# Hybrid differential attention and gated convolution layer step with cache outputs

A Trainium2 kernel in Tile, and a series of changes to it. Each change is traced through the code, then its result is given.

The kernel processes 2048 prompt tokens, 16 meta tokens and 32 sample tokens in four passes `p` of 512 prompt columns (the first also takes the 48 meta and sample columns) over four heads `h`. `w_load` and `x_load` split weights and inputs into high and low F32R halves, `proj` accumulates three TensorE products of them in a PSUM bank, and the `ev_*` functions evacuate it on VectorE, with further steps on ScalarE and GpSimd. `unit_a` builds keys, values, queries and gates, reloading earlier keys and values from the DRAM tiles `ksd` and `vd`; `attend` forms two score sets, their softmax difference and the product with the values, and `unit_c` does the convolution part. Results go to `cat` and `cat_s`, and `out_first` and `out_rest` multiply them by the two column halves of `w_out`, add the residual and normalise. Every SBUF and PSUM tile takes a slot of its pool tag, and semaphores generated from the tile accesses order writers, readers and slot reuse.

## The inputs

The reference program's inputs, by name, type and shape:

~~~text
x_prompt: float32 [1, 2048, 1024]
x_sample: float32 [1, 32, 1024]
cache_k: float32 [1, 1, 528, 4, 128]
cache_v: float32 [1, 1, 528, 4, 128]
state_conv: float32 [1, 1, 2, 512]
meta_tokens: float32 [16, 1024]
rel_bias: float32 [32, 4]
norm_g: float32 [1, 1024]
w_in: float32 [1, 1024, 4096]
conv_w: float32 [1, 3, 512]
lambda_q1: float32 [1, 64]
lambda_k1: float32 [1, 64]
lambda_q2: float32 [1, 64]
lambda_k2: float32 [1, 64]
subln_g: float32 [1, 128]
w_out: float32 [1, 1024, 1024]
final_g: float32 [1024]
~~~

## The kernel

This version passes the check below.

~~~python
import math
from contextlib import ExitStack
import numpy as np
import concourse.bass as bass
import concourse.tile as tile
from concourse import mybir
from concourse.masks import make_identity
from concourse._compat import with_exitstack
F32 = mybir.dt.float32
F32R = mybir.dt.float32r
AF = mybir.ActivationFunctionType
ALU = mybir.AluOpType
AX = mybir.AxisListType
P = 128
D = 1024
KT = D // P
SEQ = 2048
NS = 32
NM = 16
NX = NS + NM
PAST = 512
H = 4
NK = NM + SEQ
QT = 512
NQ = SEQ // QT
EPS = 1e-6
NEG = -1e30
BIG = 3e38
WIN = 256
LV = WIN + P - 1
NP = (12, 6)
XB = 6
CQ, CK, CV, CZ, CB, CC, CU, CG = range(0, 32, 4)
def rel_bucket(rel):
    n = np.abs(rel)
    nf = np.maximum(n, 1).astype(np.float32)
    large = 8 + (np.log(nf / np.float32(8)) / np.float32(math.log(16.0)) * np.float32(8)).astype(np.int32)
    return np.where(rel > 0, 16, 0) + np.where(n < 8, n, np.minimum(large, 15))
@with_exitstack
def hybrid_step(ctx: ExitStack, tc: tile.TileContext, x, xT, ckT, cv, scT, rel_bias, norm_g, w_in,
                conv_w, lam_in, subln_g, w_out, final_g, ohd,
                y_p, y_s, kT_p, v_p, cT_p, kT_s, v_s, cT_s):
    nc = tc.nc
    pool = lambda name, bufs, **kw: ctx.enter_context(tc.tile_pool(name=name, bufs=bufs, **kw))
    const = pool("const", 1)
    xp = pool("xp", 1)
    wp = pool("wp", 2)
    kv = pool("kv", 1)
    pp = pool("pp", 1)
    gp = pool("gp", 8)
    rp = pool("rp", 4)
    op = pool("op", 3)
    ap = pool("ap", 2)
    sm = pool("sm", 3)
    one = pool("one", 1)
    dram = pool("dram", 1, space=bass.MemoryType.DRAM)
    ps_j = pool("ps_j", 2, space=bass.MemoryType.PSUM)
    ps_s = pool("ps_s", 3, space=bass.MemoryType.PSUM)
    ps_t = pool("ps_t", 2, space=bass.MemoryType.PSUM)
    ps_o = pool("ps_o", 1, space=bass.MemoryType.PSUM)
    V, S, G, T = nc.vector, nc.scalar, nc.gpsimd, nc.tensor
    S.preload_act_table_set("natural_log_exp_and_others")
    f32 = lambda a: a.bitcast(F32) if a.dtype == F32R else a
    dma = lambda out, in_: nc.sync.dma_start(f32(out), f32(in_))
    g_tile = lambda n=564: gp.tile([P, 564], F32, tag="g", name="g")[:, :n]
    o_tile = lambda n=QT: op.tile([P, QT], F32, tag="o", name="o")[:, :n]
    r_tile = lambda n=560: rp.tile([P, 560], F32R, tag="r", name="r")[:, :n]
    ident = const.tile([P, P], F32, name="ident")
    make_identity(nc, ident)
    ones = const.tile([P, P], F32, name="ones")
    V.memset(ones, 1.0)
    ones_r = const.tile([P, P], F32R, name="ones_r")
    V.tensor_copy(ones_r, ones)
    ng = const.tile([P, KT], F32, name="ng")
    dma(ng, norm_g.rearrange("o (k p) -> p (o k)", p=P))
    cw = const.tile([P, 3, 4], F32, name="cw")
    g2 = const.tile([P, 1], F32, name="g2")
    hist = const.tile([P, 4, 2], F32, name="hist")
    V.memset(hist, 0.0)
    scs = const.tile([P, 4, 2], F32, name="scs")
    am = [const.tile([96, 256], F32R, name=f"am{i}", tag=f"am{i}") for i in range(2)]
    ms = [const.tile([96, P], F32R, name=f"ms{i}", tag=f"ms{i}") for i in range(H)]
    for t_ in am + ms:
        V.memset(f32(t_), 0.0)
    xh, xl = {}, {}
    rbs = {}
    def x_stats(p):
        ssq = sm.tile([P, 8], F32, tag="ssq", name="ssq", bufs=1)
        for j in range(8):
            xr = one.tile([P, QT], F32, tag="xt", name="xr", bufs=XB)
            r0 = NX + QT * p + P * (j // 2)
            dma(xr, x[r0:r0 + P, 512 * (j % 2):512 * (j % 2) + 512])
            S.activation(xr, xr, AF.Square, accum_out=ssq[:, j:j + 1])
        ssp, var, r, w = (sm.tile([P, 4], F32, tag=f"x{i}", name=f"x{i}", bufs=1) for i in range(4))
        V.tensor_reduce(ssp, ssq.rearrange("p (t i) -> p t i", i=2), op=ALU.add, axis=AX.X)
        rsqrt(r, ssp, var, w, 1.0 / D)
        return r
    def x_rms(p, r):
        rb = one.tile([P, NX + QT], F32, tag="rb", name="rb")
        pb = ps_j.tile([P, 512], F32, tag="pj", name="pb")
        dg = one.tile([P, QT], F32, tag="xt", name="dg", bufs=XB)
        with tc.high_priority():
            V.tensor_tensor(by_tile(dg), ident.unsqueeze(1).broadcast_to([P, 4, P]),
                            r.unsqueeze(2).broadcast_to([P, 4, P]), op=ALU.mult)
            T.matmul(pb, lhsT=ones, rhs=dg, start=True, stop=True)
            S.copy(rb[:, :QT], pb)
        rbs[p] = rb
    sqt = lambda n: rp.tile([P, 560], F32, tag="r", name="sq")[:, :n]
    def x_load(p):
        c0 = 0 if p == 0 else NX + QT * p
        tw = NX + QT if p == 0 else QT
        if p == 0:
            acc = [None, None]
        for k in range(KT):
            xt = g_tile(tw) if p == 0 else one.tile([P, QT], F32, tag="xt", name="xt", bufs=XB)
            dma(xt, xT[P * k:P * (k + 1), c0:c0 + tw])
            xh[k] = xp.tile([P, NX + QT], F32R, tag=f"xh{k}", name=f"xh{k}")
            xl[k] = xp.tile([P, NX + QT], F32R, tag=f"xl{k}", name=f"xl{k}")
            with tc.high_priority():
                S.activation(xh[k][:, :tw], xt, AF.Copy, scale=ng[:, k:k + 1])
                V.scalar_tensor_tensor(xl[k][:, :tw], xt, ng[:, k:k + 1], f32(xh[k][:, :tw]),
                                       op0=ALU.mult, op1=ALU.subtract)
            if p == 0:
                i = (1, 0, 1, 0, 1, 0, 0, 0)[k]
                sq = sqt(tw)
                (G.tensor_tensor(sq, xt, xt, op=ALU.mult) if i else S.activation(sq, xt, AF.Square))
                if acc[i] is None:
                    acc[i] = sq
                else:
                    (G if i else V).tensor_tensor(acc[i], acc[i], sq, op=ALU.add)
        if p == 0:
            rb = one.tile([P, NX + QT], F32, tag="rb", name="rb")
            for i in range(2):
                c = slice(280 * i, 280 * (i + 1))
                var, w = (pp.tile([P, 512], F32, tag="p1", name="xv", bufs=NP[1])[:, :280] for _ in range(2))
                ps = ps_t.tile([P, 2, 256], F32, tag="pt", name="pss").rearrange("p a b -> p (a b)")[:, :280]
                parts = [a[:, c] for a in acc if a is not None]
                for j, a in enumerate(parts):
                    T.matmul(ps, lhsT=ones, rhs=a, start=(j == 0), stop=(j == len(parts) - 1))
                with tc.high_priority():
                    rsqrt(rb[:, c], ps, var, w, 1.0 / D)
            rbs[0] = rb
    def rsqrt(r, ssum, var, w, scale):
        V.tensor_scalar(var, ssum, scale, EPS, op0=ALU.mult, op1=ALU.add)
        S.activation(r, var, AF.Ln)
        S.activation(r, r, AF.Exp, scale=-0.5)
        V.tensor_tensor(w, r, r, op=ALU.mult)
        V.tensor_tensor(w, w, var, op=ALU.mult)
        V.tensor_scalar(w, w, -0.5, 1.5, op0=ALU.mult, op1=ALU.add)
        V.tensor_tensor(r, r, w, op=ALU.mult)
    def softplus_neg(out, z):
        V.tensor_scalar(out, z, -1.0, 40.0, op0=ALU.mult, op1=ALU.min)
        S.activation(out, out, AF.Exp)
        S.activation(out, out, AF.Ln, bias=1.0)
        V.scalar_tensor_tensor(out, z, -1.0, out, op0=ALU.mult, op1=ALU.max)
    pre = {}
    def w_load(col, p):
        wr = wp.tile([P, KT, P], F32, tag="wraw", name="wr")
        dma(wr, w_in[col])
        w2 = []
        for i in range(2):
            wh = wp.tile([P, KT // 2, P], F32R, tag="wh", name="wh", bufs=4)
            wl = wp.tile([P, KT // 2, P], F32R, tag="wl", name="wl", bufs=4)
            wi = wr[:, KT // 2 * i:KT // 2 * (i + 1)]
            S.copy(wh, wi)
            (V if (col in (CK, CV) if p == 0 else col in (CQ, CZ)) else G).tensor_tensor(wl, wi, f32(wh), op=ALU.subtract)
            w2.append((wh, wl))
        return w2
    def proj(col, p, evac):
        w2 = pre.pop((col, p), None) or w_load(col, p)
        if p > 0:
            blks = [(0, QT)]
        elif col < CK or CZ <= col < CC or col >= CG:
            blks = [(NM, 288), (288, 560)]
        else:
            blks = [(0, 280), (280, 560)]
        for b0, b1 in blks:
            if p == 0 and col == CV:
                ps = ps_s.tile([P, 512], F32, tag="s", name="pj")[:, :b1 - b0]
            else:
                ps = ps_j.tile([P, 512], F32, tag="pj", name="pj")[:, :b1 - b0]
            for k in range(KT):
                wh, wl = w2[k // 4]
                for i, (a, b) in enumerate(((wh, xh), (wh, xl), (wl, xh))):
                    T.matmul(ps, lhsT=a[:, k % 4], rhs=b[k][:, b0:b1],
                             start=(k == 0 and i == 0), stop=(k == KT - 1 and i == 2))
            evac(ps, b0, b1)
    ksd = [dram.tile([2, P, NK], F32, name=f"ksd{h}", tag=f"ksd{h}") for h in range(H)]
    vd = [dram.tile([2, P, 16, P], F32, name=f"vd{h}", tag=f"vd{h}") for h in range(H)]
    cat = [dram.tile([P, 4, KT, P], F32, name=f"cat{p}", tag=f"cat{p}") for p in range(NQ)]
    cat_s = dram.tile([P, KT, NS], F32, name="cat_s")
    by_tile = lambda a: a.rearrange("p (t c) -> p t c", c=P)
    sig_l = {}
    def unit_a(h, p):
        tw = NX + QT if p == 0 else QT
        f0 = NM if p == 0 else 0
        smp = slice(tw - NS, tw)
        k0 = 0 if p == 0 else NM + QT * p
        kn = f0 + QT
        st = {}
        k32, kh, kl = g_tile(tw), r_tile(tw), r_tile(tw)
        def ev_k(ps, b0, b1):
            V.tensor_tensor(k32[:, b0:b1], ps, rbs[p][:, b0:b1], op=ALU.mult)
            S.copy(kh[:, b0:b1], k32[:, b0:b1])
            G.tensor_tensor(kl[:, b0:b1], k32[:, b0:b1], f32(kh[:, b0:b1]), op=ALU.subtract)
        proj(CK + h, p, ev_k)
        dma(kT_p[h, :, k0:k0 + kn], k32[:, :kn])
        ks = [kv.tile([P, NK], F32R, tag=f"ks{i}", name=f"ks{i}") for i in range(2)]
        for i, src in enumerate((kh, kl)):
            if p > 0:
                dma(ks[i][:, :k0], ksd[h][i, :, :k0])
            dma(ks[i][:, k0:k0 + kn], src[:, :kn])
        if p < NQ - 1:
            for i, src in enumerate((kh, kl)):
                dma(ksd[h][i, :, k0:k0 + kn], src[:, :kn])
        st["ks"] = ks
        if p == 0:
            dma(kT_s[h], k32[:, smp])
            kts = one.tile([P, PAST], F32, tag="xt", name="kts", bufs=XB)
            dma(kts, ckT[h, :, :PAST])
            ktn = one.tile([P, NX], F32, tag="ktn", name="ktn")
            dma(ktn[:, :NM], ckT[h, :, PAST:])
            V.tensor_copy(ktn[:, NM:], k32[:, smp])
            st["kts"] = kts, ktn
        v32t = g_tile(tw)
        def ev_v(ps, b0, b1):
            V.tensor_tensor(v32t[:, b0:b1], ps, rbs[p][:, b0:b1], op=ALU.mult)
        proj(CV + h, p, ev_v)
        vh = kv.tile([P, 16, P], F32R, tag="vh", name="vh")
        vl = kv.tile([P, 16, P], F32R, tag="vl", name="vl")
        if p > 0:
            dma(vh[:, :4 * p], vd[h][0, :, :4 * p])
            dma(vl[:, :4 * p], vd[h][1, :, :4 * p])
        new = slice(4 * p, 4 * p + 4)
        ptp, ptg = (ps_s, "s") if p == 0 else (ps_j, "pj")
        pt = ptp.tile([P, 512], F32, tag=ptg, name="ptv").rearrange("p (j d) -> p j d", d=P)
        for j in range(4):
            T.transpose(pt[:, j], v32t[:, f0 + P * j:f0 + P * (j + 1)], ident)
        v32 = one.tile([P, QT], F32, tag="xt", name="v32", bufs=XB) if p == 3 else g_tile(512)
        v32 = v32.rearrange("p (j d) -> p j d", d=P)
        S.copy(v32, pt)
        V.tensor_copy(vh[:, new], v32)
        G.tensor_tensor(vl[:, new], v32, f32(vh[:, new]), op=ALU.subtract)
        r0 = NM + QT * p
        dma(v_p[r0:r0 + QT, h].rearrange("(j q) d -> q j d", q=P), v32)
        if p < NQ - 1:
            dma(vd[h][0, :, new], vh[:, new])
            dma(vd[h][1, :, new], vl[:, new])
        if p == 0:
            pe = ptp.tile([P, 512], F32, tag=ptg, name="pte")
            pm = pe[:NM, P:2 * P]
            T.transpose(pe[:NS, :P], v32t[:, smp], ident)
            T.transpose(pm, v32t[:, :NM], ident)
            ve = one.tile([NX, P], F32, tag="ve", name="ve")
            S.copy(ve[:NS], pe[:NS, :P])
            S.copy(ve[NS:], pm)
            dma(v_s[:, h], ve[:NS])
            dma(v_p[:NM, h], ve[NS:NX])
            m = ms[h]
            S.copy(m[32:48], pm)
            S.copy(m[0:16], pm)
            V.tensor_tensor(m[64:80], pm, f32(m[32:48]), op=ALU.subtract)
            cvt = one.tile([P, 4, P], F32, tag="xt", name="cvt", bufs=XB)
            dma(cvt, cv[:PAST, h].rearrange("(j q) d -> q j d", q=P))
            cvn = one.tile([NX, P], F32, tag="cvn", name="cvn")
            dma(cvn[:NM], cv[PAST:PAST + NM, h])
            dma(cvn[NM:NX], ve[:NS])
            st["cvt"] = [cvt[:, j] for j in range(4)] + [cvn]
        st["v"] = (vh, vl)
        qh, ql = (one.tile([P, NX + QT], F32R, tag=f"q{i}", name=f"q{i}", bufs=2)[:, :tw] for i in range(2))
        q32 = g_tile(tw)
        qs = None
        if p == 0:
            qs = one.tile([P, 2 * NS], F32, tag="qs", name="qs")
            G.memset(qs, 0.0)
        def ev_q(ps, b0, b1):
            V.scalar_tensor_tensor(q32[:, b0:b1], ps, -0.125, rbs[p][:, b0:b1], op0=ALU.mult, op1=ALU.mult)
            S.copy(qh[:, b0:b1], q32[:, b0:b1])
            G.tensor_tensor(ql[:, b0:b1], q32[:, b0:b1], f32(qh[:, b0:b1]), op=ALU.subtract)
            if p == 0 and b1 == tw:
                for c in range(2):
                    V.tensor_copy(qs[64 * c:64 * c + 64, NS * c:NS * (c + 1)], q32[64 * c:64 * c + 64, smp])
        proj(CQ + h, p, ev_q)
        st["q"] = qh, ql
        st["qs"] = qs
        z32, l1 = g_tile(tw), g_tile(tw)
        def ev_z(ps, b0, b1):
            V.tensor_tensor(z32[:, b0:b1], ps, rbs[p][:, b0:b1], op=ALU.mult)
            softplus_neg(l1[:, b0:b1], z32[:, b0:b1])
        proj(CZ + h, p, ev_z)
        st["z"] = (z32, l1)
        return st
    def coefs(nm, l, nch, pn, lam=None):
        n = nm.shape[1]
        lam = lam2 if lam is None else lam
        cf = sm.tile([P, 2, 5], F32, tag="cf", name="cf")[:pn, :n, :nch]
        r = sm.tile([P, 2], F32, tag="r2", name="r2")[:pn, :n]
        if nch == 1:
            V.reciprocal(cf, l)
            V.tensor_tensor(cf, cf, lam[:pn].unsqueeze(2), op=ALU.mult)
            return cf
        M = sm.tile([P, 2], F32, tag="M2", name="M2")[:pn, :n]
        V.tensor_reduce(M, nm, op=ALU.min, axis=AX.X)
        V.tensor_tensor(nm, nm, M.unsqueeze(2).broadcast_to([pn, n, nch]), op=ALU.subtract)
        S.activation(nm, nm, AF.Exp, scale=-1.0)
        V.tensor_tensor(l, l, nm, op=ALU.mult)
        V.tensor_reduce(M, l, op=ALU.add, axis=AX.X)
        V.reciprocal(r, M)
        V.tensor_tensor(r, r, lam[:pn], op=ALU.mult)
        V.tensor_tensor(cf, nm, r.unsqueeze(2).broadcast_to([pn, n, nch]), op=ALU.mult)
        return cf
    def softmax_diff(pn, chunks, mm, bz):
        nch = len(chunks)
        nm = sm.tile([P, 2, 5], F32, tag="nm", name="nm")[:pn, :, :nch]
        l = sm.tile([P, 2, 5], F32, tag="l", name="l")[:pn, :, :nch]
        pr = []
        for j, (c0, w) in enumerate(chunks):
            pr.append([pp.tile([P, 512], F32, tag=f"p{c}", name=f"p{c}", bufs=NP[c])[:pn, :w] for c in range(2)])
            ss = [ps_s.tile([P, 512], F32, tag="s", name="s")[:pn, :w] for _ in range(2)]
            mm(ss, c0, w)
            for c, s in enumerate(ss):
                if j == nch - 1:
                    V.tensor_tensor_reduce(s, s, bz[:, 512 - w:], 1.0, BIG, ALU.add, ALU.min,
                                           accum_out=nm[:, c, j:j + 1])
                else:
                    V.tensor_reduce(nm[:, c, j:j + 1], s, op=ALU.min, axis=AX.X)
                S.activation(pr[j][c], s, AF.Exp, bias=nm[:, c, j:j + 1], scale=-1.0, accum_out=l[:, c, j:j + 1])
        cf = coefs(nm, l, nch, pn)
        for j, (a0, a1) in enumerate(pr):
            G.tensor_scalar(a0, a0, cf[:, 0, j:j + 1], 1.0, op0=ALU.mult, op1=ALU.mult)
            V.scalar_tensor_tensor(a0, a1, cf[:, 1, j:j + 1], a0, op0=ALU.mult, op1=ALU.add)
        return [a0 for a0, _ in pr]
    def chunks_of(t):
        n = t + 1
        g = -(-(NM + P * n) // 512)
        cuts = [n * j // g for j in range(g + 1)]
        cols = [0] + [NM + P * c for c in cuts[1:]]
        return [(cols[j], cols[j + 1] - cols[j]) for j in range(g)]
    def cols(a, c, w):
        for (c0, cw_), tl in zip(*a):
            if c0 <= c and c + w <= c0 + cw_:
                return tl[:, c - c0:c - c0 + w]
    def post(n, o32, sq, z, l1, dst):
        sqh = op.tile([P, QT], F32R, tag="sqh", name="sqh", bufs=1)[:, :n]
        sql = op.tile([P, QT], F32R, tag="sql", name="sql", bufs=1)[:, :n]
        V.tensor_copy(sqh, sq)
        V.tensor_tensor(sql, sq, f32(sqh), op=ALU.subtract)
        ps = ps_o.tile([P, 512], F32, tag="po", name="pss")[:, :n]
        T.matmul(ps, lhsT=ones_r, rhs=sqh, start=True, stop=False)
        T.matmul(ps, lhsT=ones_r, rhs=sql, start=False, stop=True)
        f = o_tile(n)
        S.activation(f, ps, AF.Ln, scale=1.0 / P, bias=leps[:, 0:1])
        V.scalar_tensor_tensor(f, f, 0.5, l1, op0=ALU.mult, op1=ALU.add)
        S.activation(f, f, AF.Exp, scale=-1.0)
        V.scalar_tensor_tensor(o32, o32, g2[:, 0:1], f, op0=ALU.mult, op1=ALU.mult)
        G.tensor_tensor(o32, o32, z, op=ALU.mult)
        dma(dst, by_tile(o32) if n == QT else o32)
    def attend(h, p, st):
        qh, ql = st["q"]
        ks, (vh, vl), (z32, l1) = st["ks"], st["v"], st["z"]
        f0 = NM if p == 0 else 0
        o32, sq = o_tile(), o_tile()
        for b in range(2):
            tl = [4 * p + 2 * b, 4 * p + 2 * b + 1]
            aa = []
            for t in tl:
                qs = slice(f0 + P * (t - 4 * p), f0 + P * (t - 4 * p + 1))
                def mm(ps, col, w):
                    for i, (a, b) in enumerate(((qh, ks[0]), (qh, ks[1]), (ql, ks[0]))):
                        for c in range(2):
                            r = slice(64 * c, 64 * c + 64)
                            T.matmul(ps[c], lhsT=a[r, qs], rhs=b[r, col:col + w], start=(i == 0), stop=(i == 2))
                ch = chunks_of(t)
                aa.append((ch, softmax_diff(P, ch, mm, st["bz"])))
            po = ps_o.tile([P, 512], F32, tag="po", name="po")[:, :256]
            npair = tl[0] // 2 + 1
            for j in range(npair):
                pt = ps_t.tile([P, 2, 256], F32, tag="pt", name="pt")
                last = j == npair - 1
                if last:
                    V.memset(pt[:, 1, :P], 0.0)
                for i in range(2):
                    for qi in range(2):
                        if last and i == 1 and qi == 0:
                            continue
                        T.transpose(pt[:, i, P * qi:P * (qi + 1)], cols(aa[qi], NM + P * (2 * j + i), P), ident)
                ah = ap.tile([P, 2, 256], F32R, tag="ah", name="ah")
                al = ap.tile([P, 2, 256], F32R, tag="al", name="al")
                S.copy(ah, pt)
                V.tensor_tensor(al, pt, f32(ah), op=ALU.subtract)
                for i in range(2):
                    kt = 2 * j + i
                    T.matmul(po, lhsT=vh[:, kt], rhs=ah[:, i], start=(kt == 0), stop=False)
                    T.matmul(po, lhsT=vh[:, kt], rhs=al[:, i], start=False, stop=False)
                    T.matmul(po, lhsT=vl[:, kt], rhs=ah[:, i], start=False, stop=False)
            pm = ps_t.tile([P, 2, 256], F32, tag="pt", name="pm")[:NM, 0]
            for qi in range(2):
                T.transpose(pm[:, P * qi:P * (qi + 1)], cols(aa[qi], 0, NM), ident)
            m = am[b]
            S.copy(m[0:16], pm)
            V.tensor_tensor(m[32:48], pm, f32(m[0:16]), op=ALU.subtract)
            S.copy(m[64:80], pm)
            T.matmul(po, lhsT=ms[h], rhs=m, start=False, stop=True)
            S.copy(o32[:, 256 * b:256 * (b + 1)], po)
            S.activation(sq[:, 256 * b:256 * (b + 1)], po, AF.Square)
        post(QT, o32, sq, z32[:, f0:f0 + QT], l1[:, f0:f0 + QT], cat[p][:, :, h])
    def attend_sample(h, st):
        kts, cvt, q2, (z32, l1) = st["kts"], st["cvt"], st["qs"], st["z"]
        m = 2 * NS
        chunks = [(0, PAST), (PAST, NX)]
        bs = o_tile(160)[:m]
        for c in range(2):
            V.tensor_copy(bs[NS * c:NS * (c + 1)], st["bz"][:NS, 512 - WIN:512 - WIN + 160])
        nm = sm.tile([P, 1, 5], F32, tag="nms", name="nms", bufs=1)[:m, :, :2]
        l = sm.tile([P, 1, 5], F32, tag="ls", name="ls", bufs=1)[:m, :, :2]
        aa = []
        for j, (c0, w) in enumerate(chunks):
            s = ps_s.tile([P, 512], F32, tag="s", name="s")[:m, :w]
            T.matmul(s, lhsT=q2, rhs=kts[j], start=True, stop=True)
            lo = (0, 160 - NX, 160)
            V.tensor_tensor(s[:, w - (lo[j + 1] - lo[j]):], s[:, w - (lo[j + 1] - lo[j]):], bs[:, lo[j]:lo[j + 1]],
                            op=ALU.add)
            V.tensor_reduce(nm[:, 0, j:j + 1], s, op=ALU.min, axis=AX.X)
            a = pp.tile([P, 512], F32, tag="p0", name="as", bufs=NP[0])[:m, :w]
            S.activation(a, s, AF.Exp, bias=nm[:, 0, j:j + 1], scale=-1.0, accum_out=l[:, 0, j:j + 1])
            aa.append(a)
        cf = coefs(nm, l, 2, m, lam_s)
        for j, a in enumerate(aa):
            V.tensor_scalar(a, a, cf[:, 0, j:j + 1], None, op0=ALU.mult)
        pt = ps_t.tile([P, 5, m], F32, tag="pt", name="pts")
        aT = o_tile(5 * m).rearrange("p (j q) -> p j q", q=m)
        for j in range(5):
            kn = P if j < 4 else NX
            T.transpose(pt[:kn, j], cols((chunks, aa), P * j, kn), ident[:m, :m])
        S.copy(aT[:, :4], pt[:, :4])
        S.copy(aT[:NX, 4], pt[:NX, 4])
        po = ps_o.tile([P, 512], F32, tag="po", name="pos")[:, :m]
        for j in range(5):
            kn = P if j < 4 else NX
            T.matmul(po, lhsT=cvt[j][:kn], rhs=aT[:kn, j], start=(j == 0), stop=(j == 4))
        o32, sq = o_tile(m), o_tile(NS)
        S.copy(o32, po)
        o32 = o32[:, :NS], o32[:, NS:]
        V.tensor_tensor(o32[0], o32[0], o32[1], op=ALU.add)
        S.activation(sq, o32[0], AF.Square)
        post(NS, o32[0], sq, z32[:, NM + QT:], l1[:, NM + QT:], cat_s[:, h])
    def unit_c(u, p):
        tw = NX + QT if p == 0 else QT
        bn = tw + 4 if p == 0 else tw + 2
        ch = g_tile(bn)
        f0 = NM if p == 0 else 0
        hn = f0 + QT
        V.tensor_copy(ch[:, 0:2], hist[:, u])
        if p == 0:
            V.tensor_copy(ch[:, 2 + hn:4 + hn], scs[:, u])
        c32 = g_tile(tw)
        def ev_c(ps, b0, b1):
            V.tensor_tensor(c32[:, b0:b1], ps, rbs[p][:, b0:b1], op=ALU.mult)
            G.tensor_tensor(c32[:, b0:b1], c32[:, b0:b1], rbs[p][:, b0:b1], op=ALU.mult)
        proj(CC + u, p, ev_c)
        def spans(b0, b1):
            return [(b0, min(b1, hn), 2)] + ([(hn, b1, 4)] if b1 > hn else [])
        def ev_u(ps, b0, b1):
            for s0, s1, off in spans(b0, b1):
                V.tensor_tensor(ch[:, s0 + off:s1 + off], ps[:, s0 - b0:s1 - b0], c32[:, s0:s1], op=ALU.mult)
        proj(CU + u, p, ev_u)
        V.tensor_copy(hist[:, u], ch[:, hn:hn + 2])
        if p == 0:
            dma(cT_s[P * u:P * (u + 1)], ch[:, bn - 2:])
        if p == NQ - 1:
            dma(cT_p[P * u:P * (u + 1)], ch[:, bn - 2:])
        yc = g_tile(bn - 2)
        V.tensor_scalar(yc, ch[:, :bn - 2], cw[:, 0, u:u + 1], None, op0=ALU.mult)
        V.scalar_tensor_tensor(yc, ch[:, 1:bn - 1], cw[:, 1, u:u + 1], yc, op0=ALU.mult, op1=ALU.add)
        V.scalar_tensor_tensor(yc, ch[:, 2:], cw[:, 2, u:u + 1], yc, op0=ALU.mult, op1=ALU.add)
        t4 = g_tile(tw)
        for s0, s1, off in spans(f0, tw):
            G.tensor_tensor(yc[:, s0 + off - 2:s1 + off - 2], yc[:, s0 + off - 2:s1 + off - 2], rbs[p][:, s0:s1],
                            op=ALU.mult)
        def ev_b(ps, b0, b1):
            for s0, s1, off in spans(b0, b1):
                V.tensor_tensor(t4[:, s0:s1], ps[:, s0 - b0:s1 - b0], yc[:, s0 + off - 2:s1 + off - 2], op=ALU.mult)
        proj(CB + u, p, ev_b)
        e, zc = g_tile(tw), g_tile(tw)
        def ev_g(ps, b0, b1):
            eb = e[:, b0:b1]
            V.tensor_tensor(zc[:, b0:b1], ps, rbs[p][:, b0:b1], op=ALU.mult)
            softplus_neg(eb, zc[:, b0:b1])
            S.activation(eb, eb, AF.Exp, scale=-1.0)
            G.tensor_tensor(zc[:, b0:b1], zc[:, b0:b1], t4[:, b0:b1], op=ALU.mult)
        proj(CG + u, p, ev_g)
        V.tensor_tensor(t4[:, f0:], zc[:, f0:], e[:, f0:], op=ALU.mult)
        dma(cat[p][:, :, 4 + u], by_tile(t4[:, f0:hn]))
        if p == 0:
            dma(cat_s[:, 4 + u], t4[:, hn:])
    bvs, bzd = [], []
    lam2 = const.tile([P, 2], F32, name="lam2")
    leps = const.tile([P, 1], F32, name="leps")
    lam_s = const.tile([2 * NS, 1], F32, name="lam_s")
    def load_small():
        dma(g2, subln_g.rearrange("o p -> p o"))
        V.tensor_scalar(g2, g2, 0.8, None, op0=ALU.mult)
        dma(cw, conv_w.rearrange("o j (u p) -> p (o j) u", p=P))
        dma(scs, scT.rearrange("(u p) j -> p u j", p=P))
    def bias_rows():
        rbt = const.tile([32, H], F32, name="rbt")
        dma(rbt, rel_bias)
        oh = pp.tile([P, 512], F32, tag="p1", name="oh", bufs=NP[1])[:32, :LV]
        dma(oh, ohd)
        for h in range(H):
            pv = ps_j.tile([P, 512], F32, tag="pj", name="pv")[:, :LV]
            T.matmul(pv, lhsT=rbt[:, h:h + 1].broadcast_to([32, P]), rhs=oh, start=True, stop=True)
            bvec = pp.tile([P, 512], F32, tag="p1", name="bvec", bufs=NP[1])[:, :LV]
            S.activation(bvec, pv, AF.Copy, scale=-1.0)
            bvs.append(bvec)
    def prep_small():
        for h in range(H):
            bd = dram.tile([P, LV + 1], F32, name=f"bd{h}", tag=f"bd{h}")
            dma(bd[:, :LV], bvs[h])
            w = g_tile(512)
            G.memset(w[:, :512 - WIN], 0.0)
            src = bd[:, :]
            toep = bass.AP(tensor=src.tensor, offset=src.offset + P - 1, ap=[[LV, P], [1, WIN]])
            dma(w[:, 512 - WIN:], toep)
            V.tensor_scalar(w[:64, 448:], w[:64, 448:], -NEG, None, op0=ALU.add)
            bzd.append(dram.tile([P, 512], F32, name=f"bz{h}", tag=f"bz{h}"))
            dma(bzd[h], w)
        lt = g_tile(256).rearrange("p (a d) -> p a d", d=64)
        dma(lt, lam_in.rearrange("a d -> (a d)").partition_broadcast(P).rearrange("p (a d) -> p a d", d=64))
        V.tensor_tensor(lt[:, 0], lt[:, 0], lt[:, 1], op=ALU.mult)
        V.tensor_tensor(lt[:, 2], lt[:, 2], lt[:, 3], op=ALU.mult)
        ls = const.tile([P, 2], F32, name="ls")
        V.tensor_reduce(ls[:, 0:1], lt[:, 0], op=ALU.add, axis=AX.X)
        V.tensor_reduce(ls[:, 1:2], lt[:, 2], op=ALU.add, axis=AX.X)
        S.activation(ls, ls, AF.Exp)
        sg = const.tile([P, 2], F32, name="sg")
        V.tensor_tensor(lam2[:, 1:2], ls[:, 1:2], ls[:, 0:1], op=ALU.subtract)
        V.tensor_scalar(lam2[:, 1:2], lam2[:, 1:2], -(0.8 - 0.6), None, op0=ALU.add)
        V.memset(lam2[:, 0:1], 1.0)
        V.tensor_scalar(sg[:, 0:1], lam2[:, 1:2], -1.0, 1.0, op0=ALU.mult, op1=ALU.max)
        V.tensor_tensor(sg[:, 0:1], sg[:, 0:1], lam2[:, 1:2], op=ALU.max)
        V.reciprocal(sg[:, 1:2], sg[:, 0:1])
        V.tensor_scalar(lam2, lam2, sg[:, 1:2], None, op0=ALU.mult)
        for c in range(2):
            V.tensor_copy(lam_s[NS * c:NS * (c + 1)], lam2[NS * c:NS * (c + 1), c:c + 1])
        V.tensor_tensor(leps, sg[:, 1:2], sg[:, 1:2], op=ALU.mult)
        V.tensor_scalar(leps, leps, EPS, None, op0=ALU.mult)
    y0 = [dram.tile([P, 512], F32, name=f"y0_{t}", tag=f"y0_{t}") for t in range(17)]
    ssq0 = const.tile([P, 17], F32, name="ssq0")
    def w_half(n):
        if n == 0:
            his = [xp.tile([P, NX + QT], F32R, tag=f"xh{k}", name=f"woh{k}")[:, :512] for k in range(KT)]
            los = [xp.tile([P, NX + QT], F32R, tag=f"xl{k}", name=f"wol{k}")[:, :512] for k in range(KT)]
        else:
            ks = [kv.tile([P, NK], F32R, tag=f"ks{c}", name=f"wo{c}") for c in range(2)]
            his = [ks[k // 4][:, 512 * (k % 4):512 * (k % 4 + 1)] for k in range(KT)]
            los = [r_tile(512) for _ in range(4)]
            los += [one.tile([P, NX + QT], F32R, tag=f"q{i}", name=f"wq{i}", bufs=2)[:, :QT] for _ in range(2) for i in range(2)]
        for k in range(KT):
            wr = g_tile(512) if n == 1 and k >= 4 else one.tile([P, QT], F32, tag="xt", name="wr", bufs=XB)
            dma(wr, w_out[P * k:P * (k + 1), 512 * n:512 * (n + 1)])
            S.copy(his[k], wr)
            (G if k % 2 else V).tensor_tensor(los[k], wr, f32(his[k]), op=ALU.subtract)
        return his, los
    def load_cat(t, rows, spare=False):
        ct = wp.tile([P, KT, P], F32, tag="wraw", name="ct")
        dma(ct[:, :, :rows], cat_s if t == 16 else cat[t // 4][:, t % 4])
        parts = []
        for i in range(2):
            c = ct[:, 4 * i:4 * i + 4, :rows]
            if spare:
                chh, cll = [pp.tile([P, 4, P], F32R, tag="p0", name="cs", bufs=NP[0]) for _ in range(2)]
            else:
                chh = wp.tile([P, 4, P], F32R, tag="wh", name="chh", bufs=4)
                cll = wp.tile([P, 4, P], F32R, tag="wl", name="cll", bufs=4) if t < 16 else chh
            S.copy(chh[:, :, :rows], c)
            lo = cll[:, :, :rows] if t < 16 else cll[:, :, rows:2 * rows]
            (V if spare or t == 16 else G).tensor_tensor(lo, c, f32(chh[:, :, :rows]), op=ALU.subtract)
            parts.append((chh, cll))
        hi, lo = ([parts[k // 4][j][:, k % 4] for k in range(KT)] for j in range(2))
        return hi, lo if t < 16 else None
    def half_product(y, c, w, rows, ssq):
        chh, cll = c
        ps = ps_j.tile([P, 512], F32, tag="pj", name="po")
        if cll is None:
            for k in range(KT):
                for i in range(2):
                    T.matmul(ps[:2 * rows], lhsT=chh[k][:, :2 * rows], rhs=w[i][k],
                             start=(k == 0 and i == 0), stop=(k == KT - 1 and i == 1))
            lo = g_tile(512)[:rows]
            S.copy(lo, ps[rows:2 * rows])
            V.tensor_tensor(y, lo, y, op=ALU.add)
        ps = ps[:rows]
        for k in range(KT if cll is not None else 0):
            for i, (a, b) in enumerate(((chh, w[0]), (cll, w[0]), (chh, w[1]))):
                T.matmul(ps, lhsT=a[k][:, :rows], rhs=b[k], start=(k == 0 and i == 0), stop=(k == KT - 1 and i == 2))
        V.tensor_tensor(y, ps, y, op=ALU.add)
        S.activation(g_tile(512)[:rows], y, AF.Square, accum_out=ssq)
    def rows_of(t):
        return (NS, 0) if t == 16 else (P, NX + P * t)
    def out_first(ts, w):
        for t in ts:
            rows, x0 = rows_of(t)
            c = load_cat(t, rows)
            y = g_tile(512)[:rows]
            dma(y, x[x0:x0 + rows, :512])
            half_product(y, c, w, rows, ssq0[:rows, t:t + 1])
            dma(y0[t][:rows], y)
    def out_rest(ts, done, w0):
        w1 = w_half(1)
        fg = [pp.tile([P, 512], F32, tag="p1", name="fg", bufs=NP[1]) for _ in range(2)]
        for n in range(2):
            dma(fg[n], final_g[512 * n:512 * (n + 1)].partition_broadcast(P))
        for t in ts:
            rows, x0 = rows_of(t)
            c = load_cat(t, rows, ts.index(t) % 2 == 1)
            y = [pp.tile([P, 512], F32, tag="p0", name="y", bufs=NP[0])[:rows] for _ in range(2)]
            if t in done:
                dma(y[0], y0[t][:rows])
            else:
                dma(y[0], x[x0:x0 + rows, :512])
                half_product(y[0], c, w0, rows, ssq0[:rows, t:t + 1])
            dma(y[1], x[x0:x0 + rows, 512:])
            ss = sm.tile([P, 1], F32, tag="ss", name="ss")[:rows]
            half_product(y[1], c, w1, rows, ss)
            var, rs, w = (sm.tile([P, 1], F32, tag=f"y{i}", name=f"y{i}")[:rows] for i in range(3))
            V.tensor_tensor(ss, ss, ssq0[:rows, t:t + 1], op=ALU.add)
            rsqrt(rs, ss, var, w, 1.0 / D)
            dst = y_s if t == 16 else y_p[P * t:P * (t + 1)]
            for n in range(2):
                V.scalar_tensor_tensor(y[n], y[n], rs, fg[n][:rows], op0=ALU.mult, op1=ALU.mult)
                dma(dst[:, 512 * n:512 * (n + 1)], y[n])
    after = (((0,), (1,), (2, 3), ()), ((0,), (1,), (2,), (3,)))
    bias_rows()
    for col in (CK, CV)[:1]:
        pre[col, 0] = w_load(col, 0)
    x_load(0)
    load_small()
    prep_small()
    for p in range(NQ):
        for h in range(H):
            st = unit_a(h, p)
            if h == 1 and p < NQ - 1:
                r = x_stats(p + 1)
            st["bz"] = one.tile([P, 512], F32, tag="bz", name="bz", bufs=1)
            dma(st["bz"], bzd[h])
            if h == H - 1 and p < NQ - 1:
                x_rms(p + 1, r)
                x_load(p + 1)
            attend(h, p, st)
            if p == 0:
                attend_sample(h, st)
            for u in after[p == NQ - 1][h]:
                unit_c(u, p)
    w0 = w_half(0)
    first = list(range(12))
    out_first(first, w0)
    out_rest(list(range(12)) + [12, 13, 16, 14, 15], first, w0)
_INS = ["x", "xT", "ckT", "cv", "scT", "rel_bias", "norm_g", "w_in", "conv_w", "lam_in", "subln_g", "w_out",
        "final_g", "ohd"]
_OUTS = [(SEQ, D), (NS, D), (H, P, NK), (NK, H, P), (512, 2), (H, P, NS), (NS, H, P), (512, 2)]
def _layout(i):
    a = {k: np.asarray(v) for k, v in i.items()}
    xs, xm, xp = a["x_sample"][0], a["meta_tokens"], a["x_prompt"][0]
    x = np.concatenate([xs, xm, xp], axis=0)
    xT = np.concatenate([xm, xp[:QT], xs, xp[QT:]], axis=0).T
    rel = np.arange(LV) - (LV - P)
    oh = np.zeros((32, LV), np.float32)
    oh[rel_bucket(rel), np.arange(LV)] += 1
    oh[15] -= 1
    d = {
        "x": x, "xT": xT,
        "ckT": a["cache_k"][0, 0].transpose(1, 2, 0),
        "cv": a["cache_v"][0, 0],
        "scT": a["state_conv"][0, 0].T,
        "w_in": a["w_in"][0].reshape(KT, P, 32, P).transpose(2, 1, 0, 3),
        "lam_in": np.concatenate([a[k] for k in ("lambda_q1", "lambda_k1", "lambda_q2", "lambda_k2")]),
        "w_out": a["w_out"][0],
        "ohd": oh,
    }
    for k in ("rel_bias", "norm_g", "conv_w", "subln_g", "final_g"):
        d[k] = a[k]
    return {k: np.ascontiguousarray(d[k]) for k in _INS}
def kernel(**inputs):
    import concourse.bacc as bacc
    from concourse.bass_utils import run_bass_kernel_spmd
    nc = bacc.Bacc("TRN2", target_bir_lowering=False, num_devices=1)
    arrays, args = {}, []
    for name, v in _layout(inputs).items():
        arrays[f"in_{name}"] = v
        args.append(nc.dram_tensor(f"in_{name}", v.shape, mybir.dt.from_np(v.dtype), kind="ExternalInput").ap())
    for i, shape in enumerate(_OUTS):
        args.append(nc.dram_tensor(f"out_{i}", shape, F32, kind="ExternalOutput").ap())
    with tile.TileContext(nc, schedule_with_timeline_sim=True) as tc:
        hybrid_step(tc, *args)
    r = run_bass_kernel_spmd(nc, [arrays], core_ids=[0])
    o = [np.asarray(r.results[0][f"out_{i}"]) for i in range(len(_OUTS))]
    c = np.ascontiguousarray
    return (o[0][None], o[1][None],
            c(o[2].transpose(2, 0, 1))[None, None], o[3][None, None], c(o[4].T)[None, None],
            c(o[5].transpose(2, 0, 1))[None, None], o[6][None, None], c(o[7].T)[None, None])
~~~

## The check

Each version is built for the chip and then run in the instruction-level simulator with its race detector on. The run must end, and the outputs must be finite and agree with the reference within bounds. A version can fail by a data race (a PSUM bank conflict among them), a semaphore race, a deadlock, NaN or inf, wrong values, a read of memory that it has not written, or a refusal by the build. The simulator fills memory that was never written with NaN and refuses most reads of bytes that still belong to an earlier tile. Tile gives a tile its slot at its first write; tiles of one tag take their slots in the order in which the code first writes them, while other ready work may be reordered; a deadlock over slots is found when the kernel is built.

## Change 1, to the kernel above

~~~diff
--- before.py
+++ after.py
@@ -48,7 +48,7 @@
     kv = pool("kv", 1)
     pp = pool("pp", 1)
     gp = pool("gp", 8)
-    rp = pool("rp", 4)
+    rp = pool("rp", 5)
     op = pool("op", 3)
     ap = pool("ap", 2)
     sm = pool("sm", 3)
@@ -267,8 +267,7 @@
             dma(cvn[NM:NX], ve[:NS])
             st["cvt"] = [cvt[:, j] for j in range(4)] + [cvn]
         st["v"] = (vh, vl)
-        qh, ql = (one.tile([P, NX + QT], F32R, tag=f"q{i}", name=f"q{i}", bufs=2)[:, :tw] for i in range(2))
-        q32 = g_tile(tw)
+        qh, ql, q32 = r_tile(tw), r_tile(tw), g_tile(tw)
         qs = None
         if p == 0:
             qs = one.tile([P, 2 * NS], F32, tag="qs", name="qs")
@@ -281,7 +280,16 @@
                 for c in range(2):
                     V.tensor_copy(qs[64 * c:64 * c + 64, NS * c:NS * (c + 1)], q32[64 * c:64 * c + 64, smp])
         proj(CQ + h, p, ev_q)
-        st["q"] = qh, ql
+        qd = []
+        for c in range(2):
+            pair = []
+            for i, src in enumerate((qh, ql)):
+                q2 = one.tile([P, QT], F32R, tag=f"q{c}{i}", name=f"q{c}{i}")
+                for half in range(2):
+                    dma(q2[64 * half:64 * half + 64], src[64 * c:64 * c + 64, f0:f0 + QT])
+                pair.append(q2)
+            qd.append(pair)
+        st["q"] = qd
         st["qs"] = qs
         z32, l1 = g_tile(tw), g_tile(tw)
         def ev_z(ps, b0, b1):
@@ -316,9 +324,9 @@
         pr = []
         for j, (c0, w) in enumerate(chunks):
             pr.append([pp.tile([P, 512], F32, tag=f"p{c}", name=f"p{c}", bufs=NP[c])[:pn, :w] for c in range(2)])
-            ss = [ps_s.tile([P, 512], F32, tag="s", name="s")[:pn, :w] for _ in range(2)]
-            mm(ss, c0, w)
-            for c, s in enumerate(ss):
+            for c in range(2):
+                s = ps_s.tile([P, 512], F32, tag="s", name="s")[:pn, :w]
+                mm(c, s, c0, w)
                 if j == nch - 1:
                     V.tensor_tensor_reduce(s, s, bz[:, 512 - w:], 1.0, BIG, ALU.add, ALU.min,
                                            accum_out=nm[:, c, j:j + 1])
@@ -356,7 +364,8 @@
         G.tensor_tensor(o32, o32, z, op=ALU.mult)
         dma(dst, by_tile(o32) if n == QT else o32)
     def attend(h, p, st):
-        qh, ql = st["q"]
+        (q0h, q0l), (q1h, q1l) = st["q"]
+        qd = st["q"]
         ks, (vh, vl), (z32, l1) = st["ks"], st["v"], st["z"]
         f0 = NM if p == 0 else 0
         o32, sq = o_tile(), o_tile()
@@ -364,12 +373,10 @@
             tl = [4 * p + 2 * b, 4 * p + 2 * b + 1]
             aa = []
             for t in tl:
-                qs = slice(f0 + P * (t - 4 * p), f0 + P * (t - 4 * p + 1))
-                def mm(ps, col, w):
-                    for i, (a, b) in enumerate(((qh, ks[0]), (qh, ks[1]), (ql, ks[0]))):
-                        for c in range(2):
-                            r = slice(64 * c, 64 * c + 64)
-                            T.matmul(ps[c], lhsT=a[r, qs], rhs=b[r, col:col + w], start=(i == 0), stop=(i == 2))
+                qs = slice(P * (t - 4 * p), P * (t - 4 * p + 1))
+                def mm(c, ps, col, w):
+                    T.matmul(ps, lhsT=qd[c][0][:, qs], rhs=ks[c][:, col:col + w], start=True, stop=False)
+                    T.matmul(ps, lhsT=qd[c][1][:, qs], rhs=ks[c][:, col:col + w], start=False, stop=True)
                 ch = chunks_of(t)
                 aa.append((ch, softmax_diff(P, ch, mm, st["bz"])))
             po = ps_o.tile([P, 512], F32, tag="po", name="po")[:, :256]
@@ -555,7 +562,7 @@
             ks = [kv.tile([P, NK], F32R, tag=f"ks{c}", name=f"wo{c}") for c in range(2)]
             his = [ks[k // 4][:, 512 * (k % 4):512 * (k % 4 + 1)] for k in range(KT)]
             los = [r_tile(512) for _ in range(4)]
-            los += [one.tile([P, NX + QT], F32R, tag=f"q{i}", name=f"wq{i}", bufs=2)[:, :QT] for _ in range(2) for i in range(2)]
+            los += [one.tile([P, QT], F32R, tag=f"q{c}{i}", name=f"wq{c}{i}") for c in range(2) for i in range(2)]
         for k in range(KT):
             wr = g_tile(512) if n == 1 and k >= 4 else one.tile([P, QT], F32, tag="xt", name="wr", bufs=XB)
             dma(wr, w_out[P * k:P * (k + 1), 512 * n:512 * (n + 1)])
~~~

The change moves `qh` and `ql` to `r_tile` with `rp` at five buffers, copies each component's rows twice into `q{c}{i}` tiles, and computes each component's scores with two 128-row matmuls into a PSUM tile allocated per component. Two things are to be checked: whether the rows of `ks[c]` pair with those of `qd[c]`, and whether the `rp` slots suffice for `kh`, `kl`, `qh` and `ql`.

The loop that fills `ks` keeps `dma(ks[i][:, k0:k0 + kn], src[:, :kn])`. So `ks[0]` holds `kh` on 128 rows: component 0 on rows 0-63 and component 1 on rows 64-127. `ks[1]` holds `kl` in the same arrangement. `qd[c][0]` holds the 64 rows of `qh` for component c twice, and `qd[c][1]` those of `ql`. The matmuls now contract all 128 rows of `ks[c]`. For c = 0 the score is (qh0 + ql0) times (kh0 + kh1): a cross product with the other component's keys, and no `kl`. For c = 1 it is (qh1 + ql1) times (kl0 + kl1): rounding residues only. Neither is a score of its component.

Per head the `r` tag takes `kh`, `kl`, `qh` and `ql`. Their last readers are DMAs into `ks`, `ksd` and `q{c}{i}` inside `unit_a`, ahead of the next head's writes, so five slots suffice.

The run therefore ends with finite numbers, but the softmax weights, `po`, `cat[p]` and `y_p` are wrong. `attend_sample` reads `kts` and `qs`, so `y_s` escapes.

Verdict: it gives wrong values.

Result: the version gave wrong values.

~~~text
output 0 (1, 2048, 1024): relative error 2.908e-01 (under 2e-2 is asked for); farthest at (0, 1947, 643): 2.371417760848999 for 0.5148890018463135
output 1 (1, 32, 1024): relative error 2.340e-06 (under 2e-2 is asked for); farthest at (0, 8, 196): -1.6488090753555298 for -1.6488254070281982
output 2 (1, 1, 2064, 4, 128): relative error 4.493e-07 (under 2e-2 is asked for); farthest at (0, 0, 731, 2, 79): 2.1500601768493652 for 2.1500658988952637
output 3 (1, 1, 2064, 4, 128): relative error 4.491e-07 (under 2e-2 is asked for); farthest at (0, 0, 67, 1, 77): 2.618046522140503 for 2.618051052093506
output 4 (1, 1, 2, 512): relative error 6.136e-07 (under 2e-2 is asked for); farthest at (0, 0, 1, 449): -1.9208518266677856 for -1.9208487272262573
[cut]
~~~

## Change 2, to the kernel above

~~~diff
--- before.py
+++ after.py
@@ -48,7 +48,7 @@
     kv = pool("kv", 1)
     pp = pool("pp", 1)
     gp = pool("gp", 8)
-    rp = pool("rp", 4)
+    rp = pool("rp", 5)
     op = pool("op", 3)
     ap = pool("ap", 2)
     sm = pool("sm", 3)
@@ -205,11 +205,12 @@
             G.tensor_tensor(kl[:, b0:b1], k32[:, b0:b1], f32(kh[:, b0:b1]), op=ALU.subtract)
         proj(CK + h, p, ev_k)
         dma(kT_p[h, :, k0:k0 + kn], k32[:, :kn])
-        ks = [kv.tile([P, NK], F32R, tag=f"ks{i}", name=f"ks{i}") for i in range(2)]
-        for i, src in enumerate((kh, kl)):
-            if p > 0:
-                dma(ks[i][:, :k0], ksd[h][i, :, :k0])
-            dma(ks[i][:, k0:k0 + kn], src[:, :kn])
+        ks = [kv.tile([P, NK], F32R, tag=f"ks{c}", name=f"ks{c}") for c in range(2)]
+        for c in range(2):
+            for i, src in enumerate((kh, kl)):
+                if p > 0:
+                    dma(ks[c][64 * i:64 * i + 64, :k0], ksd[h][i, 64 * c:64 * c + 64, :k0])
+                dma(ks[c][64 * i:64 * i + 64, k0:k0 + kn], src[64 * c:64 * c + 64, :kn])
         if p < NQ - 1:
             for i, src in enumerate((kh, kl)):
                 dma(ksd[h][i, :, k0:k0 + kn], src[:, :kn])
@@ -281,7 +282,16 @@
                 for c in range(2):
                     V.tensor_copy(qs[64 * c:64 * c + 64, NS * c:NS * (c + 1)], q32[64 * c:64 * c + 64, smp])
         proj(CQ + h, p, ev_q)
-        st["q"] = qh, ql
+        qd = []
+        for c in range(2):
+            pair = []
+            for i, src in enumerate((qh, ql)):
+                q2 = one.tile([P, QT], F32R, tag=f"q{c}{i}", name=f"q{c}{i}")
+                for half in range(2):
+                    dma(q2[64 * half:64 * half + 64], src[64 * c:64 * c + 64, f0:f0 + QT])
+                pair.append(q2)
+            qd.append(pair)
+        st["q"] = qd
         st["qs"] = qs
         z32, l1 = g_tile(tw), g_tile(tw)
         def ev_z(ps, b0, b1):
@@ -316,9 +326,9 @@
         pr = []
         for j, (c0, w) in enumerate(chunks):
             pr.append([pp.tile([P, 512], F32, tag=f"p{c}", name=f"p{c}", bufs=NP[c])[:pn, :w] for c in range(2)])
-            ss = [ps_s.tile([P, 512], F32, tag="s", name="s")[:pn, :w] for _ in range(2)]
-            mm(ss, c0, w)
-            for c, s in enumerate(ss):
+            for c in range(2):
+                s = ps_s.tile([P, 512], F32, tag="s", name="s")[:pn, :w]
+                mm(c, s, c0, w)
                 if j == nch - 1:
                     V.tensor_tensor_reduce(s, s, bz[:, 512 - w:], 1.0, BIG, ALU.add, ALU.min,
                                            accum_out=nm[:, c, j:j + 1])
@@ -356,7 +366,8 @@
         G.tensor_tensor(o32, o32, z, op=ALU.mult)
         dma(dst, by_tile(o32) if n == QT else o32)
     def attend(h, p, st):
-        qh, ql = st["q"]
+        (q0h, q0l), (q1h, q1l) = st["q"]
+        qd = st["q"]
         ks, (vh, vl), (z32, l1) = st["ks"], st["v"], st["z"]
         f0 = NM if p == 0 else 0
         o32, sq = o_tile(), o_tile()
@@ -364,12 +375,10 @@
             tl = [4 * p + 2 * b, 4 * p + 2 * b + 1]
             aa = []
             for t in tl:
-                qs = slice(f0 + P * (t - 4 * p), f0 + P * (t - 4 * p + 1))
-                def mm(ps, col, w):
-                    for i, (a, b) in enumerate(((qh, ks[0]), (qh, ks[1]), (ql, ks[0]))):
-                        for c in range(2):
-                            r = slice(64 * c, 64 * c + 64)
-                            T.matmul(ps[c], lhsT=a[r, qs], rhs=b[r, col:col + w], start=(i == 0), stop=(i == 2))
+                qs = slice(P * (t - 4 * p), P * (t - 4 * p + 1))
+                def mm(c, ps, col, w):
+                    T.matmul(ps, lhsT=qd[c][0][:, qs], rhs=ks[c][:, col:col + w], start=True, stop=False)
+                    T.matmul(ps, lhsT=qd[c][1][:, qs], rhs=ks[c][:, col:col + w], start=False, stop=True)
                 ch = chunks_of(t)
                 aa.append((ch, softmax_diff(P, ch, mm, st["bz"])))
             po = ps_o.tile([P, 512], F32, tag="po", name="po")[:, :256]
@@ -555,7 +564,7 @@
             ks = [kv.tile([P, NK], F32R, tag=f"ks{c}", name=f"wo{c}") for c in range(2)]
             his = [ks[k // 4][:, 512 * (k % 4):512 * (k % 4 + 1)] for k in range(KT)]
             los = [r_tile(512) for _ in range(4)]
-            los += [one.tile([P, NX + QT], F32R, tag=f"q{i}", name=f"wq{i}", bufs=2)[:, :QT] for _ in range(2) for i in range(2)]
+            los += [one.tile([P, QT], F32R, tag=f"q{c}{i}", name=f"wq{c}{i}") for c in range(2) for i in range(2)]
         for k in range(KT):
             wr = g_tile(512) if n == 1 and k >= 4 else one.tile([P, QT], F32, tag="xt", name="wr", bufs=XB)
             dma(wr, w_out[P * k:P * (k + 1), 512 * n:512 * (n + 1)])
~~~

The change stores `ks` by component with high and low halves stacked, copies `qh` and `ql` into four new `q{c}{i}` tiles for two 128-row score matmuls, and raises `rp` to five buffers. Two things are to be checked: whether the two matmuls in `mm` sum every needed product of `qd[c]` and `ks[c]`, and whether all pools fit SBUF with tags `q0` and `q1` still allocated.

Rows `64 * i:64 * i + 64` of `ks[c]` hold half i of component c, and each `q{c}{i}` tile holds its 64 query rows twice. The first matmul gives qh·kh + qh·kl, and the second adds ql·kh + ql·kl to the same PSUM tile with `start=False`. Every needed product is summed.

`unit_a` still takes `qh` and `ql` from tags `q0` and `q1`: 560 × 4 = 2,240 bytes, two buffers each, 8,960 bytes. The tags `q00` to `q11` are distinct and add 4 × 2,048 = 8,192. With `xt` 12,288, `rb` 2,240, `bz` 2,048, `ve` and `cvn` 1,024, `qs` 256 and `ktn` 192, pool `one` needs 35,200 bytes per partition.

The ten SBUF pools opened before it take, in bytes: `const` 6,112, `xp` 35,840, `wp` 24,576, `kv` 32,896, `pp` 36,864, `gp` 18,176, `rp` 11,200 with five buffers, `op` 10,240, `ap` 8,192, `sm` 1,376. That is 185,472. The Trainium skill's SBUF page gives about 208 KiB usable, 212,992 bytes, so about 27,500 remain. Pool `one` exceeds that by over 7,000 and cannot be placed.

Verdict: the build refuses it.

Result: the version was refused by the build.

~~~text
ValueError: Not enough space for pool "one" with 34.375 kb per partition, max_allocated=0 in MemoryType.SB. There was 26.71875 kb per partition left
  Pool allocated at kernel.py:44
  line 704, in kernel: hybrid_step(tc, *args)
~~~

## Change 3, to the kernel above

~~~diff
--- before.py
+++ after.py
@@ -267,8 +267,7 @@
             dma(cvn[NM:NX], ve[:NS])
             st["cvt"] = [cvt[:, j] for j in range(4)] + [cvn]
         st["v"] = (vh, vl)
-        qh, ql = (one.tile([P, NX + QT], F32R, tag=f"q{i}", name=f"q{i}", bufs=2)[:, :tw] for i in range(2))
-        q32 = g_tile(tw)
+        qh, ql, q32 = r_tile(tw), r_tile(tw), g_tile(tw)
         qs = None
         if p == 0:
             qs = one.tile([P, 2 * NS], F32, tag="qs", name="qs")
~~~

The change takes `qh` and `ql` from the shared `r` tag through `r_tile` instead of from their own double-buffered `q0` and `q1` tags. Two things are to be checked: whether the four `rp` slots can hold `kh`, `kl`, `qh` and `ql` in write order with each freed before its next use, and whether the `los` tiles of `w_half` still get valid slots.

Each head first writes `kh` and `kl` in `ev_k`, then `qh` and `ql` in `ev_q`: four tiles for four slots. `kh` is read by the subtraction, and `kh` and `kl` by DMAs into `ks` and `ksd`, all in `unit_a`. `qh` and `ql` are read by `mm` in `attend(h, p, st)`, which stands before the next head's `unit_a`. The DMAs into the single-buffered `ks` wait for the previous head's matmuls, also earlier code. `x_load` between `unit_a` and `attend` uses `sqt` only for `p == 0`, and those tiles end with the matmuls on `ones` before the first head. Each wait for a slot points at earlier instructions, so no circle forms. `ev_q` writes columns 16-559 at p = 0, and `attend` reads 16-527.

`w_half(1)` runs inside `out_rest`, after the last `attend`. Its four `r_tile` entries take the four freed slots. `los[4]` to `los[7]` ask for `q0`, `q1`, `q0`, `q1`, two buffers each, which no other line now uses. No later line writes `r`, `q0` or `q1`, so all eight stay valid through the last `half_product`.

Verdict: it passes the check.

Result: the version passed the check.

## Change 4, on top of change 3

~~~diff
--- before.py
+++ after.py
@@ -48,7 +48,7 @@
     kv = pool("kv", 1)
     pp = pool("pp", 1)
     gp = pool("gp", 8)
-    rp = pool("rp", 4)
+    rp = pool("rp", 5)
     op = pool("op", 3)
     ap = pool("ap", 2)
     sm = pool("sm", 3)
@@ -205,11 +205,12 @@
             G.tensor_tensor(kl[:, b0:b1], k32[:, b0:b1], f32(kh[:, b0:b1]), op=ALU.subtract)
         proj(CK + h, p, ev_k)
         dma(kT_p[h, :, k0:k0 + kn], k32[:, :kn])
-        ks = [kv.tile([P, NK], F32R, tag=f"ks{i}", name=f"ks{i}") for i in range(2)]
-        for i, src in enumerate((kh, kl)):
-            if p > 0:
-                dma(ks[i][:, :k0], ksd[h][i, :, :k0])
-            dma(ks[i][:, k0:k0 + kn], src[:, :kn])
+        ks = [kv.tile([P, NK], F32R, tag=f"ks{c}", name=f"ks{c}") for c in range(2)]
+        for c in range(2):
+            for i, src in enumerate((kh, kl)):
+                if p > 0:
+                    dma(ks[c][64 * i:64 * i + 64, :k0], ksd[h][i, 64 * c:64 * c + 64, :k0])
+                dma(ks[c][64 * i:64 * i + 64, k0:k0 + kn], src[64 * c:64 * c + 64, :kn])
         if p < NQ - 1:
             for i, src in enumerate((kh, kl)):
                 dma(ksd[h][i, :, k0:k0 + kn], src[:, :kn])
@@ -280,7 +281,16 @@
                 for c in range(2):
                     V.tensor_copy(qs[64 * c:64 * c + 64, NS * c:NS * (c + 1)], q32[64 * c:64 * c + 64, smp])
         proj(CQ + h, p, ev_q)
-        st["q"] = qh, ql
+        qd = []
+        for c in range(2):
+            pair = []
+            for i, src in enumerate((qh, ql)):
+                q2 = one.tile([P, QT], F32R, tag=f"q{c}{i}", name=f"q{c}{i}")
+                for half in range(2):
+                    dma(q2[64 * half:64 * half + 64], src[64 * c:64 * c + 64, f0:f0 + QT])
+                pair.append(q2)
+            qd.append(pair)
+        st["q"] = qd
         st["qs"] = qs
         z32, l1 = g_tile(tw), g_tile(tw)
         def ev_z(ps, b0, b1):
@@ -315,9 +325,9 @@
         pr = []
         for j, (c0, w) in enumerate(chunks):
             pr.append([pp.tile([P, 512], F32, tag=f"p{c}", name=f"p{c}", bufs=NP[c])[:pn, :w] for c in range(2)])
-            ss = [ps_s.tile([P, 512], F32, tag="s", name="s")[:pn, :w] for _ in range(2)]
-            mm(ss, c0, w)
-            for c, s in enumerate(ss):
+            for c in range(2):
+                s = ps_s.tile([P, 512], F32, tag="s", name="s")[:pn, :w]
+                mm(c, s, c0, w)
                 if j == nch - 1:
                     V.tensor_tensor_reduce(s, s, bz[:, 512 - w:], 1.0, BIG, ALU.add, ALU.min,
                                            accum_out=nm[:, c, j:j + 1])
@@ -355,7 +365,8 @@
         G.tensor_tensor(o32, o32, z, op=ALU.mult)
         dma(dst, by_tile(o32) if n == QT else o32)
     def attend(h, p, st):
-        qh, ql = st["q"]
+        (q0h, q0l), (q1h, q1l) = st["q"]
+        qd = st["q"]
         ks, (vh, vl), (z32, l1) = st["ks"], st["v"], st["z"]
         f0 = NM if p == 0 else 0
         o32, sq = o_tile(), o_tile()
@@ -363,12 +374,10 @@
             tl = [4 * p + 2 * b, 4 * p + 2 * b + 1]
             aa = []
             for t in tl:
-                qs = slice(f0 + P * (t - 4 * p), f0 + P * (t - 4 * p + 1))
-                def mm(ps, col, w):
-                    for i, (a, b) in enumerate(((qh, ks[0]), (qh, ks[1]), (ql, ks[0]))):
-                        for c in range(2):
-                            r = slice(64 * c, 64 * c + 64)
-                            T.matmul(ps[c], lhsT=a[r, qs], rhs=b[r, col:col + w], start=(i == 0), stop=(i == 2))
+                qs = slice(P * (t - 4 * p), P * (t - 4 * p + 1))
+                def mm(c, ps, col, w):
+                    T.matmul(ps, lhsT=qd[c][0][:, qs], rhs=ks[c][:, col:col + w], start=True, stop=False)
+                    T.matmul(ps, lhsT=qd[c][1][:, qs], rhs=ks[c][:, col:col + w], start=False, stop=True)
                 ch = chunks_of(t)
                 aa.append((ch, softmax_diff(P, ch, mm, st["bz"])))
             po = ps_o.tile([P, 512], F32, tag="po", name="po")[:, :256]
@@ -554,7 +563,7 @@
             ks = [kv.tile([P, NK], F32R, tag=f"ks{c}", name=f"wo{c}") for c in range(2)]
             his = [ks[k // 4][:, 512 * (k % 4):512 * (k % 4 + 1)] for k in range(KT)]
             los = [r_tile(512) for _ in range(4)]
-            los += [one.tile([P, NX + QT], F32R, tag=f"q{i}", name=f"wq{i}", bufs=2)[:, :QT] for _ in range(2) for i in range(2)]
+            los += [one.tile([P, QT], F32R, tag=f"q{c}{i}", name=f"wq{c}{i}") for c in range(2) for i in range(2)]
         for k in range(KT):
             wr = g_tile(512) if n == 1 and k >= 4 else one.tile([P, QT], F32, tag="xt", name="wr", bufs=XB)
             dma(wr, w_out[P * k:P * (k + 1), 512 * n:512 * (n + 1)])
~~~

The change stacks the high and low key halves per component in `ks`, copies `qh` and `ql` into duplicated `q{c}{i}` tiles, computes each score with two 128-row matmuls, and gives `rp` five buffers. Two things are to be checked: whether the rows of `qd[c]` and `ks[c]` pair into the full score, and whether `w_half` can reuse the `q{c}{i}` slots after the last `attend`.

For component c, `ks[c]` carries `kh` on rows 0-63 and `kl` on rows 64-127, while `qd[c][0]` and `qd[c][1]` carry that component's `qh` and `ql` rows on both halves. The two matmuls sum qh·kh + qh·kl and ql·kh + ql·kl in one bank, which is the full score. The copies read columns `f0:f0 + QT`, 16-527 at p = 0, inside the 16-559 that `ev_q` writes. Key columns reach `k0 + kn`, the end of the last tile's chunks.

Each `q{c}{i}` tag has one buffer of 512 columns in both places. `attend` for h = 3, p = 3 is its last reader; `w_half(1)` comes later in `out_rest`, and no line writes the tag afterwards. The slots are free to reuse and stay intact. In the head loop, the slots of `ks` and `q{c}{i}` are freed by the previous head's `mm`, and the `r` slots by reads in `unit_a`, all earlier code.

`q0` and `q1` are no longer requested, so pool `one` needs 26,240 bytes. The earlier pools, with `rp` at 5 × 2,240, take 185,472. Of the roughly 208 KiB (212,992 bytes) that the Trainium skill's SBUF page calls usable, about 27,500 remain, so it fits.

Verdict: it passes the check.

Result: the version passed the check.

## Change 5, to the kernel above

~~~diff
--- before.py
+++ after.py
@@ -555,7 +555,7 @@
             ks = [kv.tile([P, NK], F32R, tag=f"ks{c}", name=f"wo{c}") for c in range(2)]
             his = [ks[k // 4][:, 512 * (k % 4):512 * (k % 4 + 1)] for k in range(KT)]
             los = [r_tile(512) for _ in range(4)]
-            los += [one.tile([P, NX + QT], F32R, tag=f"q{i}", name=f"wq{i}", bufs=2)[:, :QT] for _ in range(2) for i in range(2)]
+            los += [one.tile([P, QT], F32R, tag=f"q{c}{i}", name=f"wq{c}{i}") for c in range(2) for i in range(2)]
         for k in range(KT):
             wr = g_tile(512) if n == 1 and k >= 4 else one.tile([P, QT], F32, tag="xt", name="wr", bufs=XB)
             dma(wr, w_out[P * k:P * (k + 1), 512 * n:512 * (n + 1)])
~~~

The change gives the last four `los` tiles of `w_half(1)` four separate single-buffer tags `q{c}{i}` of width `QT`, in place of the tags `q0` and `q1` that `unit_a` uses. Two things are to be checked: whether SBUF has room for the four tags beside the existing `q0` and `q1` buffers, and whether `los[4]` to `los[7]` stay intact until the last `half_product` reads them.

`unit_a` still allocates `qh` and `ql` with `tag=f"q{i}"` and `bufs=2`: two tags × 2 × 2,240 bytes = 8,960. The new names evaluate to `q00`, `q01`, `q10` and `q11`, which match neither `q0` nor `q1`, so they get 4 × 512 × 4 = 8,192 bytes of their own. The rest of pool `one` is `xt` 6 × 2,048 = 12,288, `rb` 2,240, `bz` 2,048, `ve` 512, `cvn` 512, `qs` 256 and `ktn` 192. The sum is 35,200 bytes per partition.

Ten SBUF pools precede it: `const` 6,112, `xp` 35,840, `wp` 24,576, `kv` 32,896, `pp` 36,864, `gp` 18,176, `rp` 8,960, `op` 10,240, `ap` 8,192 and `sm` 1,376, together 183,232. The Trainium skill's SBUF page puts the usable size near 208 KiB, 212,992 bytes. About 29,760 bytes are left, more than 5,000 short.

The four `los` tiles are written once and no other line uses their tags, so their contents would survive to the last `half_product`. Space decides: pool `one` cannot be placed, and the build stops.

Verdict: the build refuses it.

Result: the version was refused by the build.

~~~text
ValueError: Not enough space for pool "one" with 34.375 kb per partition, max_allocated=0 in MemoryType.SB. There was 28.90625 kb per partition left
  Pool allocated at kernel.py:44
  line 695, in kernel: hybrid_step(tc, *args)
~~~

## Change 6, on top of change 4

~~~diff
--- before.py
+++ after.py
@@ -48,7 +48,7 @@
     kv = pool("kv", 1)
     pp = pool("pp", 1)
     gp = pool("gp", 8)
-    rp = pool("rp", 5)
+    rp = pool("rp", 4)
     op = pool("op", 3)
     ap = pool("ap", 2)
     sm = pool("sm", 3)
~~~

The change lowers the `rp` pool from five buffers to four. Two things are to be checked: whether `kh`, `kl`, `qh` and `ql`, in the order they are first written, always find a slot whose earlier readers do not wait on them, and whether the `sqt` tiles in `x_load` and the four `r_tile` entries of `los` fit in four slots.

Per head the `r` tag is first written as `kh`, `kl`, `qh`, `ql`. `kh` is read by the subtraction in `ev_k`, and `kh` and `kl` by DMAs into `ks` and, for `p < NQ - 1`, `ksd`. `qh` is also read by the subtraction giving `ql`, and eight DMAs copy both into the `q{c}{i}` tiles. All these readers stand in `unit_a`, before the next head's `ev_k`. The DMAs wait for the single buffers of `ks` and `q{c}{i}`, which the previous head's `mm` releases; `mm` reads no `r` tile and is earlier code. Four slots hold one head's four tiles, and the next head waits only on finished or earlier work.

`x_load(0)` writes eight `sqt` tiles. Those of k = 0 and k = 1 become `acc[1]` and `acc[0]`; the other six are each released by one add, so two slots serve them in turn. The matmuls on `ones` then release both accumulators. The four `r_tile` entries of `los` are written in `out_rest`, after the last head's four tiles are done, and nothing requests the tag later. They fill exactly four slots.

Verdict: it passes the check.

Result: the version passed the check.
